# A change to a kernel

A Trainium2 kernel in Tile. Each change is traced through the code before it is run; then its result is given, and at the end why.

## The inputs

From the reference program:

~~~python
D_MODEL = 1024
BATCH = 1
SEQ = 1024
DEPTH = 1
N_META = 16
GLA_WIDTH = D_MODEL // 2
GLA_HEADS = 4
GLA_DV = GLA_WIDTH // GLA_HEADS
GLA_DK = GLA_DV // 2
GLA_QK = GLA_HEADS * GLA_DK
GATE_RANK = 16
GATE_NORM = 16.0
CHUNK = 64
SUB = 16
CONV_CH = D_MODEL - GLA_WIDTH
CONV_K = 3
D_FF = 4 * D_MODEL
EPS = 1e-6
PROJ_SIZES = (GLA_QK, GLA_QK, GLA_WIDTH, GLA_WIDTH, GATE_RANK, CONV_CH, CONV_CH, CONV_CH)
PROJ_WIDTH = 2 * GLA_QK + 2 * GLA_WIDTH + GATE_RANK + 3 * CONV_CH
kernel_name = "hymba_gla_shortconv_block"
_first_inputs = setup_inputs
_narrow_inputs = setup_inputs
_drawn_inputs = setup_inputs
def setup_inputs(seed: int = 0) -> dict:
    key = jax.random.key(seed)
    ks = jax.random.split(key, 14)
    n = jax.random.normal
    return {
        'x': n(ks[0], (BATCH, SEQ, D_MODEL), jnp.float32),
        'meta_tokens': n(ks[1], (N_META, D_MODEL), jnp.float32),
        'norm_mix_w': 1.0 + 0.01 * n(ks[2], (DEPTH, D_MODEL), jnp.float32),
        'w_in': n(ks[3], (DEPTH, D_MODEL, PROJ_WIDTH), jnp.float32) * D_MODEL ** -0.5,
        'w_gate_up': n(ks[4], (DEPTH, GATE_RANK, GLA_QK), jnp.float32) * GATE_RANK ** -0.5,
        'b_gate': 0.1 * n(ks[5], (DEPTH, GLA_QK), jnp.float32),
        'gla_norm_w': 1.0 + 0.01 * n(ks[6], (DEPTH, GLA_DV), jnp.float32),
        'conv_w': n(ks[7], (DEPTH, CONV_K, CONV_CH), jnp.float32) * CONV_K ** -0.5,
        'w_out': n(ks[8], (DEPTH, D_MODEL, D_MODEL), jnp.float32) * D_MODEL ** -0.5,
        'norm_mlp_w': 1.0 + 0.01 * n(ks[9], (DEPTH, D_MODEL), jnp.float32),
        'w_up': n(ks[10], (DEPTH, D_MODEL, D_FF), jnp.float32) * D_MODEL ** -0.5,
        'w_down': n(ks[11], (DEPTH, D_FF, D_MODEL), jnp.float32) * D_FF ** -0.5,
        'norm_final_w': 1.0 + 0.01 * n(ks[12], (D_MODEL,), jnp.float32),
    }
def setup_inputs(seed=0):
    import zlib
    import numpy as np
    out = dict(_first_inputs(seed))
    spreads = {}
    factors = {'norm_mix_w': 4.48,
     'b_gate': 3.429,
     'gla_norm_w': 8.0,
     'norm_mlp_w': 7.164,
     'norm_final_w': 5.758}
    for name, (base, spread) in spreads.items():
        noise = np.random.default_rng([zlib.crc32(name.encode()), seed]).standard_normal(out[name].shape)
        drawn = base * np.exp(spread * noise) if base else spread * noise
        out[name] = jnp.asarray(drawn.astype(out[name].dtype))
    for name, factor in factors.items():
        out[name] = (out[name] * factor).astype(out[name].dtype)
    return out
def setup_inputs(seed=0):
    out = dict(_narrow_inputs(seed))
    wider = {'norm_mix_w': 3.26, 'gla_norm_w': 12.0, 'norm_mlp_w': 7.97, 'norm_final_w': 6.48}
    for name, times in wider.items():
        mean = out[name].mean()
        out[name] = (mean + times * (out[name] - mean)).astype(out[name].dtype)
    return out
def setup_inputs(seed=0):
    import zlib
    import numpy as np
    out = dict(_drawn_inputs(seed))
    spreads = {}
    factors = {}
    for name, (base, spread) in spreads.items():
        noise = np.random.default_rng([zlib.crc32(name.encode()), seed]).standard_normal(out[name].shape)
        drawn = base * np.exp(spread * noise) if base else spread * noise
        out[name] = jnp.asarray(drawn.astype(out[name].dtype))
    for name, factor in factors.items():
        out[name] = (out[name] * factor).astype(out[name].dtype)
    return out
~~~

## The kernel

This version passes the check below. Parts that the changes do not touch are left out, as marked.

~~~python
# ... lines 1 to 4 stand in the diff
from concourse.masks import make_identity
from concourse._compat import with_exitstack
F32 = mybir.dt.float32
F32R = mybir.dt.float32r
BF16 = mybir.dt.bfloat16
I32 = mybir.dt.int32
AF = mybir.ActivationFunctionType
ALU = mybir.AluOpType
PSUM = bass.MemoryType.PSUM
P = 128
D = 1024
T = 1024
NMETA = 16
KT = D // P
HALF = 512
DFF = 4096
EPS = 1e-6
CQ, CK, CV, CG, CR, CB, CC, CX = 0, 256, 512, 1024, 1536, 1552, 2064, 2576
LEVELS = [64, 32, 16, 8, 4, 2, 1]
@with_exitstack
def block_kernel(ctx: ExitStack, tc, x, meta, nmix, w_in, wgu, bgate, gnorm, conv_w,
# ... lines 26 to 29 left out
    def mul(eng, o, a, b):
        eng.tensor_tensor(o, a, b, op=ALU.mult)
    const = ctx.enter_context(tc.tile_pool(name="const", bufs=1))
    units = ctx.enter_context(tc.tile_pool(name="units", bufs=1))
    wp = ctx.enter_context(tc.tile_pool(name="wp", bufs=8))
    dram = ctx.enter_context(tc.tile_pool(name="dram", bufs=1, space=bass.MemoryType.DRAM))
    nc.scalar.preload_act_table_set("natural_log_exp_and_others")
    ident = const.tile([P, P], F32, name="ident")
    make_identity(nc, ident)
    ones = const.tile([P, P], F32, name="ones")
    nc.vector.memset(ones, 1.0)
    onesv = const.tile([P, P], F32R, name="onesv")
    nc.vector.memset(onesv.bitcast(F32), 1.0 / 128.0)
# ... lines 43 to 50 left out
    def slot(i, part, nm, n=HALF):
# ... lines 52 to 55 left out
        return (wp.tile(shape, F32R, tag="whi", name=f"wh_{nm}"), wp.tile(shape, F32R, tag="wlo", name=f"wl_{nm}"))
    def raw_tile(shape, nm):
        return wp.tile(shape, F32, tag="raw", name=f"wr_{nm}", bufs=3)
    def split(src, hl, eng=None):
        hi = nc.scalar.copy(hl[0], src)
        return hi, sub(eng or nc.vector, hl[1], src, hl[0].bitcast(F32))
    last_pow, last_sq = [None], [None]
    def rstd_of(pool, xt, junk, n, nm):
# ... lines 64 to 66 left out
        nc.gpsimd.tensor_scalar(ssq[:n], ssq[:n], 1.0 / D, EPS, op0=ALU.mult, op1=ALU.add)
        last_pow[0] = nc.gpsimd.tensor_tensor(rs[:n], ssq[:n], mhalf[:n], op=ALU.pow)
        return rs
    def split_evac(ps, uh, ul):
        hi = nc.scalar.copy(uh, ps)
        return hi, sub(nc.vector, ul, ps, uh.bitcast(F32))
    def queue_after(later, earlier):
# ... lines 74 to 79 stand in the diff
        return t
    def load_rows(w, c0, nm):
        out_ = []
        for a in range(4):
            raw = raw_tile([P, 2, HALF], f"{nm}{a}")
            nc.sync.dma_start(raw, w[a * 256:(a + 1) * 256, c0:c0 + HALF].rearrange("(a p) m -> p a m", p=P))
            for b in range(2):
                hl = pair(f"{nm}{a}{b}", [P, HALF])
                split(raw[:, b, :], hl)
                out_.append(hl)
        return out_
    with ExitStack() as p1:
        pm = p1.enter_context(tc.tile_pool(name="pm1", bufs=3, space=PSUM))
        pg = p1.enter_context(tc.tile_pool(name="pg1", bufs=1, space=PSUM))
        gp = p1.enter_context(tc.tile_pool(name="gp", bufs=1))
        def load_cols(w, c0, nm):
            out_ = []
            for a in range(2):
                raw = raw_tile([P, 4, 256], f"{nm}{a}")
                nc.sync.dma_start(raw, w[a * 512:(a + 1) * 512, c0:c0 + 256].rearrange("(a p) m -> p a m", p=P))
                for b in range(2):
                    hl = pair(f"{nm}{a}{b}", [P, 2, 256])
                    split(raw[:, 2 * b:2 * b + 2, :], hl)
                    out_.append(hl)
            return out_
        vo = p1.enter_context(tc.tile_pool(name="vo", bufs=8))
        vm = gp.tile([P, HALF], F32, name="vm")
# ... lines 107 to 112 left out
        OFF = (NMETA, 0)
        NP = (HALF + NMETA) // 2
        hnm = gp.tile([P, KT * 32 + 96], F32R, name="hnm")
        v = []
        with tc.tile_pool(name="st", bufs=2) as st:
            xts, xss = {}, {}
            def load_x(t):
                n = NMETA if t == "m" else P
                xts[t] = st.tile([P, D], F32, tag="xt", name=f"xt_{t}", bufs=3)
                nc.sync.dma_start(xts[t][:n], meta if t == "m" else x[t * P:(t + 1) * P, :])
            def norm(t, act=None, dve=None):
                n = NMETA if t == "m" else P
                xt = xts.pop(t)
                xs = st.tile([P, D], F32, tag="xs", name=f"xs_{t}")
                rs = rstd_of(st, xt[:n], xs[:n], n, f"a{t}")
                if act is not None:
                    queue_after(last_sq[0], act)
                for i in range(2):
                    c = slice(i * HALF, (i + 1) * HALF)
                    last_xs[0] = nc.vector.scalar_tensor_tensor(xs[:n, c], xt[:n, c], rs[:n], wbc[:n, c],
                                                                op0=ALU.mult, op1=ALU.mult)
                    if dve is not None:
                        queue_after(last_xs[0], dve)
                xss[t] = xs
            def transposes(t):
                xs = xss.pop(t)
                if t == "m":
                    pt = pm.tile([P, KT, NMETA], F32, tag="pm", name="ptm")
                    for k in range(KT):
                        nc.tensor.transpose(pt[:, k, :], xs[:NMETA, k * P:(k + 1) * P], ident[:NMETA, :NMETA])
                    nc.vector.memset(hnm[:, KT * 32:].bitcast(F32), 0.0)
                    hv = hnm[:, 0:KT * 32].rearrange("p (k m) -> p k m", m=32)
                    split_evac(pt, hv[:, :, 0:16], hv[:, :, 16:32])
                    for g in range(2):
                        uh, ul = hn[0][g]
                        split_evac(pt[:, 4 * g:4 * g + 4, :], uh[:, :, 0:NMETA], ul[:, :, 0:NMETA])
                    return
                h, o = divmod(t, 4)
                for g in range(2):
                    if o == 0:
                        hn[h][g] = unit(2 * h + g, f"hn{h}{g}", HALF + OFF[h])
                    uh, ul = hn[h][g]
                    pt = pm.tile([P, 4, P], F32, tag="pm", name=f"pt_{t}_{g}")
                    for k in range(4):
                        nc.tensor.transpose(pt[:, k, :], xs[:, (4 * g + k) * P:(4 * g + k + 1) * P], ident)
                    c = slice(OFF[h] + o * P, OFF[h] + (o + 1) * P)
                    hl = split_evac(pt, uh[:, :, c], ul[:, :, c])
# ... lines 160 to 162 left out
            def load_wv(a):
                raw = raw_tile([P, 2, HALF], f"v{a}")
                nc.sync.dma_start(raw, w_in[a * 256:(a + 1) * 256, CV:CV + HALF].rearrange("(a p) m -> p a m", p=P))
                for b in range(2):
# ... lines 167 to 170 left out
                    wv.append(hl)
                return lo
            v_ps = {}
            def v_part(t, ks):
# ... lines 175 to 177 left out
                for k in ks:
                    uh, ul = hn[t // 4][k // 4]
                    c = slice(OFF[t // 4] + (t % 4) * P, OFF[t // 4] + (t % 4 + 1) * P)
# ... lines 181 to 185 left out
                if ks[-1] == KT - 1:
                    vt = vo.tile([P, HALF], F32, tag="vo", name=f"v_{t}")
                    nc.scalar.copy(vt, ps)
                    v.append(vt)
            def v_meta():
                ps = pm.tile([P, HALF], F32, tag="pm", name="vm")
                meta_rows(ps, wv)
                nc.scalar.copy(vm, ps)
            load_x(0)
            wbc = load_bc(st, nmix, "wmix_bc")
# ... lines 196 to 218 left out
            for t in range(2, 7):
                load_x(t + 3) if t + 3 < 8 else None
                v_part(t, range(5))
                transposes(t + 1)
                if t == 3:
                    transposes("m")
# ... lines 225 to 231 stand in the diff
            pcs = [pm.tile([P, HALF], F32, tag="pm", name=f"pp_{nm}{i}") for i in range(2 if n == NP else 1)]
            for k in range(KT):
                wh, wl = wt[k // 2]
                uh, ul = hn[h][k // 4]
                sh = wh[:, k % 2, m * P:(m + 1) * P]
                sl = wl[:, k % 2, m * P:(m + 1) * P]
                for i, (a, b) in enumerate(((sh, uh), (sh, ul), (sl, uh))):
                    for j, ps in enumerate(pcs):
                        nc.tensor.matmul(ps[:, 0:n], a, b[:, k % 4, o + j * n:o + (j + 1) * n],
                                         start=(k == 0 and i == 0), stop=(k == KT - 1 and i == 2))
            if n == NP:
                return [ps[:, 0:n] for ps in pcs]
            return pcs[0]
        with ExitStack() as p1b:
            ga = p1b.enter_context(tc.tile_pool(name="ga", bufs=2))
            ct = p1b.enter_context(tc.tile_pool(name="ct", bufs=6))
            wgu2 = gp.tile([P, 256], F32, name="wgu2")
            nc.gpsimd.memset(wgu2, 0.0)
            nc.sync.dma_start(wgu2[0:16], wgu)
            nc.sync.dma_start(wgu2[16:32], wgu)
            with nc.allow_non_contiguous_dma(reason="small per-channel vectors"):
                bg = gp.tile([P, 2], F32, name="bg")
                nc.sync.dma_start(bg, bgate.rearrange("o (a p) -> p (o a)", p=P))
                gw = gp.tile([P, 1], F32, name="gw")
                nc.sync.dma_start(gw, gnorm.rearrange("o p -> p o"))
                cw = gp.tile([P, 3, 4], F32, name="cw")
                nc.sync.dma_start(cw, conv_w.rearrange("k (a p) -> p k a", p=P))
# ... lines 259 to 261 left out
            for s in LEVELS[2:]:
                m = gp.tile([P, 64], F32, name=f"mask{s}")
# ... lines 264 to 268 left out
                masks.append(m)
            hsel = gp.tile([P, P + 2], F32, name="hsel")
            late(nc.gpsimd.memset(hsel, 0.0))
            nc.gpsimd.memset(hsel[0:64, 2:3], 1.0)
            nc.gpsimd.memset(hsel[64:128, 3:4], 1.0)
            qtb = [gp.tile([P, 2, 256], F32, name=f"qtb{i}") for i in range(2)]
            ktb = [gp.tile([P, 2, HALF], F32, name=f"ktb{i}") for i in range(2)]
            qeb = gp.tile([P, 2, HALF], F32, name="qeb")
            for t in ktb:
                late(nc.gpsimd.memset(t, 0.0))
# ... lines 279 to 289 stand in the diff
            wg = []
            for a in range(2):
                w = wp.tile([P, 4, P], F32R, tag=("whi", "wlo")[a], name=f"wg{a}")
                nc.gpsimd.memset(w.bitcast(F32), 0.0)
# ... lines 294 to 307 stand in the diff
                mn = ct.tile([P, HALF + NMETA], F32, tag="ct", name=f"mn_{p}{h}")[:, 0:n]
                w = n // len(zs)
                for i, z in enumerate(zs):
                    c = slice(i * w, (i + 1) * w)
                    nc.scalar.activation(az[:, c], z, AF.Abs, bias=bg[:, p:p + 1])
                    nc.vector.tensor_scalar(mn[:, c], z, bg[:, p:p + 1], 0.0, op0=ALU.add, op1=ALU.min)
                nc.scalar.activation(az, az, AF.Exp, scale=-1.0)
                nc.scalar.activation(az, az, AF.Ln, bias=1.0)
                sub(nc.vector, mn, mn, az)
                o = bT[h][:, p]
# ... lines 318 to 324 stand in the diff
                pss = [pm.tile([P, HALF], F32, tag="pm", name=f"gr{h}{i}")[:, 0:n] for i in range(np_)]
                for k in range(KT):
                    for j, u in enumerate(hn[h][k // 4]):
                        for i in range(np_):
                            nc.tensor.matmul(pss[i], wg[k // 4][:, k % 4, :], u[:, k % 4, i * n:(i + 1) * n],
# ... lines 330 to 341 stand in the diff
            abuf = gp.tile([P, NC, 2, 2, P], F32, name="abuf")
            late(nc.gpsimd.memset(abuf, 0.0))
            def meta_k():
                st_ = []
                for p in range(2):
                    bm = bT[0][:, p, 0:NMETA]
                    dm = ga.tile([P, 16], F32, tag="dm", name=f"dm{p}")
                    sub(nc.vector, dm, bm[:, 15:16].broadcast_to([P, 16]), bm)
                    nc.scalar.activation(dm, dm, AF.Exp, scale=1.0 / 16)
                    kd = ga.tile([P, P], F32, tag="kdm", name=f"kdm{p}")
                    nc.vector.memset(kd[:, 32:], 0.0)
                    mul(nc.vector, kd[:, 0:16], kT[0][:, p, 0:NMETA], dm)
                    mul(nc.vector, kd[:, 16:32], kT[0][:, p, 0:NMETA], dm)
                    st_.append(kd)
                return st_
            def meta_h(st_):
                pk = pg.tile([P, HALF], F32, tag="pk", name="pkvm")
                kts = []
                for p in range(2):
                    pt = pg.tile([P, P], F32, tag="pa", name=f"pktm{p}", bufs=2)
                    nc.tensor.transpose(pt, st_[p], ident)
                    kt = ga.tile([P, P], F32, tag="ktm", name=f"ktm{p}")
                    nc.vector.tensor_copy(kt, pt)
                    kts.append(kt)
                for p in range(2):
                    nc.tensor.matmul(pk[:, p * 256:(p + 1) * 256], kts[p], vm[:, p * 256:(p + 1) * 256],
                                     start=True, stop=True)
                for p in range(2):
                    hh = ga.tile([P, P], F32, tag=f"H{p}", name=f"H{p}m", bufs=5)
                    nc.vector.tensor_copy(hh[0:64], pk[0:64, p * 256:p * 256 + P])
                    nc.vector.tensor_copy(hh[64:128], pk[64:128, p * 256 + P:p * 256 + 256])
                    H[p].append(hh)
            def half_steps(h):
                sl = slice(OFF[h], OFF[h] + HALF)
                B, Q, K = bT[h][:, :, sl], qT[h], kT[h][:, :, sl]
                chunks = lambda ap: ap.rearrange("q p (c t) -> q p c t", t=P)
                t = {}
                def dtile(nm):
                    return ga.tile([P, 2, HALF], F32, tag="d", name=f"{nm}_{h}", bufs=3)
                def q_state():
                    e = dtile("eb")
                    nc.scalar.activation(e, B, AF.Exp, scale=1.0 / 16)
                    mul(nc.vector, qeb, Q, e)
                    t["el"] = ga.tile([P, 2, NC], F32, tag="el", name=f"el_{h}")
                    nc.scalar.copy(t["el"], chunks(e)[:, :, :, P - 1])
                def k_state():
                    d = t["kd"] = dtile("kd")
                    sub(nc.gpsimd, chunks(d), chunks(B)[:, :, :, P - 1:P].broadcast_to([P, 2, NC, P]), chunks(B))
                    nc.scalar.activation(d, d, AF.Exp, scale=1.0 / 16)
                    mul(nc.gpsimd, d, K, d)
                def diag_mul():
                    t["qk"] = dtile("qk")
                    mul(nc.gpsimd, t["qk"], Q, K)
                def diag():
                    pd = pg.tile([P, NC, P], F32, tag="pk", name=f"pd_{h}")
                    for c in range(NC):
# ... lines 398 to 403 stand in the diff
                                                  pd[:, c, 0:4].unsqueeze(2).broadcast_to([P, 4, P]))
                def k_transpose(i):
                    pt = pg.tile([P, 2, 2, P], F32, tag="pk", name=f"pkt_{h}_{i}")
# ... lines 407 to 414 stand in the diff
                    for p in range(2):
# ... lines 416 to 438 stand in the diff
                    for c in range(NC):
                        for p in range(2):
                            for r in range(2):
# ... lines 442 to 449 stand in the diff
                                nc.scalar.copy(a[r0:r0 + s, :, :, r0 + s:r0 + 2 * s], pa[r0:r0 + s, :, :, bl * s:(bl + 1) * s])
                        else:
                            m = masks[li - 2].bitcast(I32).rearrange("p (n s) -> p n s", s=s)
                            nc.vector.copy_predicated(
                                a.rearrange("q c p (n t s) -> q (c p) n t s", t=2, s=s)[:, :, :, 1, :],
                                m.unsqueeze(1).broadcast_to([P, 2 * NC, 64 // s, s]),
                                pa.rearrange("q c p (n s) -> q (c p) n s", s=s))
                po, sp = {}, {}
                def output(i):
                    for r in range(2):
                        po[i, r] = pg.tile([P, 2, 2, P], F32, tag="po", name=f"po_{h}{i}{r}", bufs=2)
                    for c in range(2):
                        cc = 2 * i + c
                        for p in range(2):
                            for r in range(2):
                                rr = slice(r * 64, r * 64 + 64)
                                nc.tensor.matmul(po[i, r][:, c, p, :], H[p][NC * h + cc][rr], qeb[rr, p, cc * P:(cc + 1) * P],
                                                 start=(c == 0 and p == 0), stop=False)
                    for c in range(2):
                        cc = 2 * i + c
                        for p in range(2):
                            for r in range(2):
                                hd = 2 * p + r
                                nc.tensor.matmul(po[i, r][:, c, p, :], v[NC * h + cc][:, hd * P:(hd + 1) * P],
                                                 abuf[:, cc, p, r, :], start=False, stop=(c == 1 and p == 1))
                def square(i, r):
                    of = po[i, r].rearrange("q c p t -> q (c p t)")
                    sq = pg.tile([P, HALF], F32, tag="pa", name=f"sq_{h}{i}{r}", bufs=2)
# ... lines 478 to 556 stand in the diff
                    wsg = [load_cols(w_in, CG, "g0")]
# ... lines 558 to 571 stand in the diff
            for h in range(2):
                for j in range(4):
                    ps = proj(wsg[j // 2], j % 2, h, f"g{j}{h}")
                    sg = ct.tile([P, HALF + 2], F32, tag="ct", name=f"sg{j}{h}")
                    ins = nc.scalar.activation(sg[:, 0:HALF], ps, AF.Silu)
                    queue_after(ins, last_exp[0])
                    sgs[j] = sg
                yu[h] = [unit(2 * h, f"y{h}0"), unit(2 * h + 1, f"y{h}1")]
                for j in range(4):
                    y = sgs[j][:, 0:HALF]
                    for i in range(2):
                        y2 = y.rearrange("q (i c t) -> q i c t", i=2, t=P)[:, i]
                        mul(nc.vector, y2, yn[h, i, j % 2][:, :, j // 2, :], y2)
                    split_evac(y, yu[h][0][0][:, j, :], yu[h][0][1][:, j, :])
                    split_evac(yc[j][h], yu[h][1][0][:, j, :], yu[h][1][1][:, j, :])
    pools.append(ctx.enter_context(tc.tile_pool(name="units2", bufs=1, reuse_waits="tile")))
    pm = {t: ctx.enter_context(tc.tile_pool(name=f"pm2{t}", bufs=4, space=PSUM, reuse_waits="tile")) for t in "ab"}
    def bank(tag, nm):
        return pm[tag].tile([P, HALF], F32, tag=tag, name=nm)
    def plus(eng, o, a, b):
        return eng.tensor_tensor(o, a, b, op=ALU.add)
# ... lines 593 to 604 left out
    def up_load(g):
        raws = []
        for kk in range(2):
            raw = raw_tile([P, 4, 256], f"up{g}{kk}")
            nc.sync.dma_start(raw, w_up[kk * 512:(kk + 1) * 512, g * 256:(g + 1) * 256].rearrange("(a p) m -> p a m", p=P))
            raws.append(raw)
# ... lines 611 to 626 left out
    up_stack = ExitStack()
# ... lines 628 to 646 left out
    def put(g, z, p=None):
        nc.vector.scalar_tensor_tensor(z, z, 0.0, z, op0=ALU.max, op1=ALU.mult)
        if p:
            store(g, p, z)
    def up_first(g):
        e1 = ps3.tile([P, HALF], F32, tag="e1", name=f"e1_{g}", bufs=2)
        pa, pb = banks[g] = bank("a", f"ua{g}"), bank("b", f"ub{g}")
        up_prod(g, "1", pa, True)
        nc.scalar.copy(e1, pa)
        up_prod(g, "2", pb, True)
        plus(nc.vector, e1, pb, e1)
        put(g, e1, "1")
        z11[g] = e1
    raws = {}
    with tc.tile_pool(name="p2", bufs=1, reuse_waits="tile") as p2:
# ... lines 662 to 668 left out
        def w_out_tile(n, t):
            h, o = divmod(t, 4)
            ps = bank("ba"[n], f"mo{n}{t}")
            c = slice(o * P, (o + 1) * P)
            mm3(ps, lambda k: (yu[h][k // 4][0][:, k % 4, c], yu[h][k // 4][1][:, k % 4, c]), lambda k: wo[k], KT, True)
            return ps
        def residual(n, t, ps, ht):
# ... lines 676 to 678 left out
            mul(nc.vector, xs, ht, wbc[:, n * HALF:(n + 1) * HALF])
# ... lines 680 to 682 left out
            if n == 0:
                nc.gpsimd.tensor_scalar(sq, sq, 1.0 / D, EPS, op0=ALU.mult, op1=ALU.add)
                sq0[t] = sq
            else:
                nc.gpsimd.tensor_scalar(sq, sq, 1.0 / D, sq0[t], op0=ALU.mult, op1=ALU.add)
                nc.gpsimd.tensor_tensor(rs2[:, t:t + 1], sq, mone, op=ALU.pow)
            return xs
        def transposes(n, t, xs):
            pt = bank("ab"[n], f"pt2_{n}_{t}").rearrange("p (k c) -> p k c", c=P)
            for k in range(4):
                nc.tensor.transpose(pt[:, k, :], xs[:, k * P:(k + 1) * P], ident)
            return pt
# ... lines 695 to 697 left out
        def b_ops(n, t, pt):
            h, o = divmod(t, 4)
            if n == 0 and h == 0:
# ... lines 701 to 703 left out
                nc.scalar.copy(f, pt)
                split(f, cols("1", o))
            elif n == 0:
# ... lines 707 to 709 left out
                sub(nc.vector, f, pt, b11f[o])
                split(f, cols("5", o))
            elif h == 0:
# ... lines 713 to 715 left out
                nc.scalar.copy(f, pt)
                split(f, cols("2", o))
            else:
# ... lines 719 to 721 left out
                sub(nc.vector, t2, pt, t1f[o])
                split(t2, cols("6", o))
                split(pt, cols("3", o))
# ... lines 725 to 732 left out
        xts, prev = {}, None
        for i in range(3):
            xts[seq[i]] = load_x(*seq[i])
        for i, nt in enumerate(seq):
# ... lines 737 to 743 left out
            if prev is not None:
                b_ops(*prev, transposes(*prev, xs))
# ... lines 746 to 748 left out
            prev = nt
# ... lines 750 to 752 left out
        b_ops(*prev, transposes(*prev, xs))
# ... lines 754 to 756 left out
    with tc.tile_pool(name="p3", bufs=1, reuse_waits="tile") as p3:
        raws[2] = up_load(2)
        hp = ctx.enter_context(tc.tile_pool(name="hp", bufs=1, side="right", reuse_waits="tile"))
        hres = []
        def load_h(pool, ts):
            for t in ts:
                ht = pool.tile([P, D], F32, name=f"h{t}")
                nc.sync.dma_start(ht, hD[t])
                hres.append(ht)
        for g in range(NG):
# ... lines 767 to 770 left out
            def evac(ps, nm):
                e = p3.tile([P, HALF], F32, tag="e", name=f"{nm}_{g}", bufs=NE)
                evacs.append(nc.scalar.copy(e, ps))
# ... lines 774 to 776 left out
            pa, pb = banks.pop(g)
            pc = bank("b", f"uc{g}")
            up_ready(g + 1, "12" if g else "")
            up_prod(g, "6", pa, False)
            ev = evac(pa, "ev")
# ... lines 782 to 785 left out
            up_prod(g, "7", pa, False)
            ew = evac(pa, "ew")
            up_ready(g + 1, "7")
            plus(nc.gpsimd, ew, ew, e5)
            put(g, ew, "4")
            up_prod(g, "3", pc, False)
            plus(nc.vector, ev, pc, ev)
            put(g, ev)
# ... lines 794 to 801 left out
            up_prod(g, "4", pa, False)
            e4 = p3.tile([P, HALF], F32, tag="e", name=f"e4_{g}", bufs=NE)
            nc.scalar.activation(e4, pa, AF.Relu)
            put(g, e4, "2")
# ... lines 806 to 809 left out
    with tc.tile_pool(name="p4", bufs=1, reuse_waits="tile") as p4:
# ... lines 811 to 814 left out
        quads = {"B": [free[0], free[4], free[8], free[10], free[12]],
                 "A": [free[1], free[5], free[9], free[11], free[13]]}
        cnt = {"A": 0, "B": 0}
        def quad(side, nm):
            i, part = quads[side][cnt[side] % 5]
            cnt[side] += 1
            return slot(i, part, f"{side}{nm}").bitcast(F32)
# ... lines 822 to 825 left out
        def b_load(c, kk, j):
            q = quad("B", f"{c}{kk}{j}")
            w = w_down[c * 1024:(c + 1) * 1024, j * HALF:(j + 1) * HALF]
            nc.sync.dma_start(q, w.rearrange("(g k p) m -> k p g m", k=2, p=P)[kk])
            return q
        def prep(c):
            nm = f"{c}"
            def emit(p, a, b, n):
# ... lines 834 to 839 left out
                for t in range(4):
                    hl = pair(f"d{nm}{p}{t}", [P, 4, P])
                    split(a[:, :, t * P:(t + 1) * P], hl)
                    av.append(hl)
# ... lines 844 to 847 left out
            yield emit("1", a1, b11, 0)
# ... lines 849 to 855 left out
            yield emit("2", a2, b21, 1)
            t2 = quad("B", f"t{nm}")
            sub(nc.vector, b11, b12, b11)
            yield emit("5", a5, b11, 2)
            a7 = a_load(c, "7")
            sub(nc.vector, t2, b22, b11)
            yield emit("6", a6, t2, 3)
            a3 = a_load(c, "3")
            sub(nc.vector, b12, b22, b12)
            yield emit("7", a7, b12, 4)
            a4 = a_load(c, "4")
            sub(nc.vector, b21, b21, t2)
            yield emit("3", a3, b22, 5)
            yield emit("4", a4, b21, 6)
        def down_prod(ps, av, u, t, start):
            mm3(ps, lambda k: (av[t][0][:, k, :], av[t][1][:, k, :]), lambda k: (u[0][:, k, :], u[1][:, k, :]), 4, start)
        def stages():
            for c in range(4):
                for n, o in enumerate(prep(c)):
                    yield c, D_ORDER[n], o
        ssq = {}
        def square(t, n, add):
# ... lines 878 to 880 left out
            if t in ssq:
                nc.gpsimd.tensor_scalar(q, q, 1.0 / D, ssq[t], op0=ALU.mult, op1=ALU.add)
                nc.gpsimd.tensor_tensor(q, q, mhalf, op=ALU.pow)
                for m in (1 - n, n):
                    xs = p4.tile([P, HALF], F32, tag="xs", name=f"of_{t}{m}", bufs=4)
                    ms = slice(m * HALF, (m + 1) * HALF)
                    i = nc.vector.scalar_tensor_tensor(xs, hres[t][:, ms], q, wbc[:, ms], op0=ALU.mult, op1=ALU.mult)
                    if add is not None:
                        queue_after(i, add)
# ... lines 890 to 893 left out
        st = stages()
        cur = next(st)
        pa, pc, late = [None] * 4, [None] * 4, []
        while cur is not None:
# ... lines 898 to 901 left out
            for t in range(4):
# ... lines 903 to 910 left out
                add = None
                o = {"1": h11, "2": h11, "6": h12, "5": h22, "7": h22, "3": h12, "4": h21}[p]
                tt = t + 4 if p in "574" else t
                add = nc.vector.scalar_tensor_tensor(o, ps, rs2[:, tt:tt + 1], o, op0=ALU.mult, op1=ALU.add)
# ... lines 915 to 920 left out
def kernel(**inputs):
# ... lines 922 to 930 left out
    for name in names:
# ... lines 932 to 935 left out
        args.append(nc.dram_tensor(f"in_{name}", a.shape, mybir.dt.from_np(a.dtype), kind="ExternalInput").ap())
    args.append(nc.dram_tensor("out_0", (T, D), F32, kind="ExternalOutput").ap())
# ... lines 938 to 941 left out
~~~

## The check

Each version is built for the chip and then run in the instruction-level simulator with its race detector on. The run must end, and the outputs must be finite and agree with the reference within bounds. A version can fail by a data race, a semaphore race, a deadlock, NaN or inf, wrong values, a read of memory that it has not written, or a refusal by the build. The simulator fills memory that was never written with NaN and refuses most reads of bytes that still belong to an earlier tile. Tile gives a tile its slot at its first write; tiles of one tag take their slots in the order in which the code first writes them, while other ready work may be reordered; a deadlock over slots is found when the kernel is built.

## Change 1, to the kernel above

~~~diff
--- before.py
+++ after.py
@@ -1,4 +1,4 @@
-from contextlib import ExitStack
+from contextlib import ExitStack, contextmanager
 import concourse.bass as bass
 import concourse.tile as tile
 from concourse import mybir
@@ -74,6 +74,17 @@
         tc.add_manual_dep(later.ins, earlier.ins.name,
                           mybir.DependencyInfo(mybir.DependencyClass.NoSync, mybir.DependencyReason.DATA),
                           reason="queue order")
+    queue_last = {}
+    @contextmanager
+    def ordered():
+        n = len(nc.cur_bb.bb.instructions)
+        yield
+        for i in nc.cur_bb.bb.instructions[n:]:
+            prev = queue_last.get(i.engine)
+            if prev is not None:
+                tc.add_manual_dep(i, prev, mybir.DependencyInfo(mybir.DependencyClass.NoSync, mybir.DependencyReason.DATA),
+                                  reason="queue order")
+            queue_last[i.engine] = i.name
     def load_bc(pool, row, nm):
         t = pool.tile([P, D], F32, tag="wbc", name=nm)
         nc.sync.dma_start(t, row.broadcast_to([P, D]))
@@ -225,7 +236,7 @@
                 v_part(t, range(5, KT))
                 norm(t + 2) if t + 2 < 8 else None
             v_meta()
-            wq = load_cols(w_in, CQ, "q")
+            wk = load_cols(w_in, CK, "k")
             v_part(7, range(KT))
         def proj(wt, m, h, nm, meta=False):
             n, o = (NP, 0) if meta and h == 0 else (HALF, OFF[h])
@@ -279,11 +290,6 @@
             NQ = 6
             qT, kT, bT = zip(*[[gp.tile([P, 2, HALF + (nm != "q") * OFF[h]], F32, tag="qkb", name=f"{nm}T{h}", bufs=NQ)
                                 for nm in "qkb"] for h in range(2)])
-            wk = load_cols(w_in, CK, "k")
-            for p in range(2):
-                for h in range(2):
-                    ps = proj(wq, p, h, f"q{p}{h}")
-                    nc.scalar.mul(qT[h][:, p], ps, 0.125)
             wr = raw_tile([P, KT, 16], "gr")
             with nc.allow_non_contiguous_dma(reason="16 columns"):
                 nc.sync.dma_start(wr, w_in[:, CR:CR + 16].rearrange("(k p) m -> p k m", p=P))
@@ -294,14 +300,16 @@
                 nc.scalar.copy(w[:, :, 0:16], wr[:, 4 * a:4 * a + 4])
                 sub(nc.vector, w[:, :, 16:32], wr[:, 4 * a:4 * a + 4], w[:, :, 0:16].bitcast(F32))
                 wg.append(w)
-            for p in range(2):
-                for h in range(2):
-                    ps = proj(wk, p, h, f"k{p}{h}", True)
-                    if h == 0:
-                        for i in range(2):
-                            nc.scalar.copy(kT[0][:, p, i * NP:(i + 1) * NP], ps[i])
-                    else:
-                        nc.scalar.copy(kT[1][:, p], ps)
+            wq = load_cols(w_in, CQ, "q")
+            def k_proj(p, h):
+                ps = proj(wk, p, h, f"k{p}{h}", True)
+                if h == 0:
+                    for i in range(2):
+                        nc.scalar.copy(kT[0][:, p, i * NP:(i + 1) * NP], ps[i])
+                else:
+                    nc.scalar.copy(kT[1][:, p], ps)
+            def q_proj(p, h):
+                nc.scalar.mul(qT[h][:, p], proj(wq, p, h, f"q{p}{h}"), 0.125)
             def gates(zs, p, h):
                 n = HALF + OFF[h]
                 az = ct.tile([P, HALF + NMETA], F32, tag="ct", name=f"az_{p}{h}")[:, 0:n]
@@ -318,7 +326,7 @@
                 for c, e in ([(0, NMETA)] if h == 0 else []) + [(c, c + P) for c in range(OFF[h], n, P)]:
                     nc.vector.tensor_tensor_scan(o[:, c:e], ones[:, :e - c], mn[:, c:e], 0.0,
                                                  op0=ALU.mult, op1=ALU.add)
-            for h in range(2):
+            def gate_input(h):
                 np_ = 2 - h
                 n = (HALF + OFF[h]) // np_
                 g2 = ct.tile([P, HALF + NMETA], F32, tag="ct", name=f"g2_{h}")
@@ -330,12 +338,15 @@
                                              start=(k == 0 and j == 0), stop=(k == KT - 1 and j == 1))
                 for i in range(np_):
                     nc.scalar.copy(g2[:, i * n:(i + 1) * n], pss[i])
-                for p in range(2):
-                    zs = [pg.tile([P, HALF], F32, tag="pa", name=f"z{p}{h}{i}", bufs=2)[:, 0:n] for i in range(np_)]
-                    for i in range(np_):
-                        nc.tensor.matmul(zs[i], wgu2[:, p * P:(p + 1) * P], g2[:, i * n:(i + 1) * n],
-                                         start=True, stop=True)
-                    gates(zs, p, h)
+                return g2
+            def gate(g2, p, h):
+                np_ = 2 - h
+                n = (HALF + OFF[h]) // np_
+                zs = [pg.tile([P, HALF], F32, tag="pa", name=f"z{p}{h}{i}", bufs=2)[:, 0:n] for i in range(np_)]
+                for i in range(np_):
+                    nc.tensor.matmul(zs[i], wgu2[:, p * P:(p + 1) * P], g2[:, i * n:(i + 1) * n],
+                                     start=True, stop=True)
+                gates(zs, p, h)
             H = [[], []]
             yn, last_exp = {}, [None]
             NC = 4
@@ -398,6 +409,9 @@
                         for p in range(2):
                             nc.tensor.matmul(pd[:, c, :], t["qk"][:, p, c * P:(c + 1) * P],
                                              hsel[:, 2 - 2 * p:2 - 2 * p + P], start=(p == 0), stop=(p == 1))
+                    t["pd"] = pd
+                def diag_put():
+                    pd = t["pd"]
                     for c in range(NC):
                         nc.vector.copy_predicated(abuf[:, c].rearrange("q p r t -> q (p r) t"),
                                                   ident.bitcast(I32).unsqueeze(1).broadcast_to([P, 4, P]),
@@ -407,8 +421,10 @@
                     for c in range(2):
                         for p in range(2):
                             nc.tensor.transpose(pt[:, c, p, :], t["kd"][:, p, (2 * i + c) * P:(2 * i + c + 1) * P], ident)
+                    t["pkt"] = pt
+                def k_put(i):
                     t["kdt", i] = ga.tile([P, 2, 2, P], F32, tag="kdt", name=f"kdt_{h}_{i}")
-                    nc.scalar.copy(t["kdt", i], pt)
+                    nc.scalar.copy(t["kdt", i], t["pkt"])
                 def state(c):
                     ci = NC * h + c
                     pk = pg.tile([P, 2, P], F32, tag="pk", name=f"pkv_{ci}")
@@ -416,23 +432,31 @@
                         for r in range(2):
                             nc.tensor.matmul(pk[r * 64:r * 64 + 64, p, :], t["kdt", c // 2][:, c % 2, p, r * 64:r * 64 + 64],
                                              v[ci][:, (2 * p + r) * P:(2 * p + r + 1) * P], start=True, stop=True)
+                    t["pkv"] = pk
+                def state_put(c):
+                    ci = NC * h + c
+                    pk = t["pkv"]
                     for p in range(2):
                         hh = ga.tile([P, P], F32, tag=f"H{p}", name=f"H{p}_{ci}", bufs=5)
                         nc.vector.scalar_tensor_tensor(hh, H[p][ci], t["el"][:, p, c:c + 1], pk[:, p, :],
                                                        op0=ALU.mult, op1=ALU.add)
                         H[p].append(hh)
-                def level(li):
+                def v5(ap, s):
+                    return ap.rearrange("q p (n t s) -> q p n t s", t=2, s=s)
+                def decay(li):
                     s = LEVELS[li]
-                    v5 = lambda ap: ap.rearrange("q p (n t s) -> q p n t s", t=2, s=s)
-                    d = v5(dtile(f"d{s}"))
-                    b = v5(B)
+                    d = t["d", li] = v5(dtile(f"d{s}"), s)
+                    b = v5(B, s)
                     ref = b[:, :, :, 0, s - 1:s].broadcast_to([P, 2, 256 // s, s])
                     sub(nc.gpsimd, d[:, :, :, 1, :], b[:, :, :, 1, :], ref)
                     sub(nc.gpsimd, d[:, :, :, 0, :], ref, b[:, :, :, 0, :])
                     nc.scalar.activation(d, d, AF.Exp, scale=1.0 / 16)
-                    mul(nc.vector, v5(ktb[li % 2])[:, :, :, 0, :], v5(K)[:, :, :, 0, :], d[:, :, :, 0, :])
+                def level(li):
+                    s = LEVELS[li]
+                    d = t["d", li]
+                    mul(nc.vector, v5(ktb[li % 2], s)[:, :, :, 0, :], v5(K, s)[:, :, :, 0, :], d[:, :, :, 0, :])
                     mul(nc.vector, qtb[li % 2].rearrange("q p (n s) -> q p n s", s=s),
-                        v5(Q)[:, :, :, 1, :], d[:, :, :, 1, :])
+                        v5(Q, s)[:, :, :, 1, :], d[:, :, :, 1, :])
                 def scores(li):
                     s = LEVELS[li]
                     pas = [pg.tile([P, NC, 2, 64], F32, tag="pa", name=f"pa{s}_{h}{r}", bufs=2) for r in range(2)]
@@ -442,8 +466,11 @@
                                 rr = slice(r * 64, r * 64 + 64)
                                 nc.tensor.matmul(pas[r][:, c, p, :], ktb[li % 2][rr, p, c * P:(c + 1) * P],
                                                  qtb[li % 2][rr, p, c * 64:(c + 1) * 64], start=True, stop=True)
+                    t["pa"] = pas
+                def scores_put(li):
+                    s = LEVELS[li]
                     for r in range(2):
-                        a, pa = abuf[:, :, :, r, :], pas[r]
+                        a, pa = abuf[:, :, :, r, :], t["pa"][r]
                         if s >= 32:
                             for bl in range(64 // s):
                                 r0 = bl * 2 * s
@@ -478,79 +505,127 @@
                     nc.scalar.activation(sq, of, AF.Square)
                     sp[i, r] = [ct.tile([P, HALF], F32R, tag=f"s{x}", name=f"s{x}_{h}{i}{r}", bufs=1) for x in "hl"]
                     split_evac(sq, *sp[i, r])
+                def mean(i, r):
+                    ms = t["ms", r] = pg.tile([P, HALF], F32, tag="pa", name=f"ms_{h}{i}{r}", bufs=2)
+                    nc.tensor.matmul(ms, onesv, sp[i, r][0], start=True, stop=False)
+                    nc.tensor.matmul(ms, onesv, sp[i, r][1], start=False, stop=True)
                 def norm_out(i, r):
                     of = po[i, r].rearrange("q c p t -> q (c p t)")
-                    ms = pg.tile([P, HALF], F32, tag="pa", name=f"ms_{h}{i}{r}", bufs=2)
-                    nc.tensor.matmul(ms, onesv, sp[i, r][0], start=True, stop=False)
-                    nc.tensor.matmul(ms, onesv, sp[i, r][1], start=False, stop=True)
                     y = vo.tile([P, 2, 2, P], F32, tag="vo", name=f"yn_{h}{i}{r}")
                     yf = y.rearrange("q c p t -> q (c p t)")
+                    ms = t["ms", r]
                     nc.scalar.activation(yf, ms, AF.Ln, bias=epst)
                     last = nc.scalar.activation(yf, yf, AF.Exp, scale=-0.5)
                     nc.vector.scalar_tensor_tensor(yf, of, gw, yf, op0=ALU.mult, op1=ALU.mult)
                     yn[h, i, r] = y
                     last_exp[0] = last
                 st = lambda f, *a: (lambda: f(*a))
-                front = [st(k_state), st(diag_mul), st(level, 0), st(k_transpose, 0), st(k_transpose, 1)]
-                side = {0: [st(diag)], 1: [st(q_state), st(state, 0)], 2: [st(state, 1)],
-                        3: [st(state, 2)], 4: [] if h else [st(state, 3)], 5: [], 6: []}
+                L = range(2)
+                pe = {0: [st(k_transpose, 0)], 1: [st(k_transpose, 1)], 2: [st(diag)]}
+                pe.update({3 + li: [st(scores, li)] for li in range(7)})
+                for c in range(NC - h):
+                    pe[4 + c].append(st(state, c))
+                rest = {n: [] for n in range(17)}
+                rest[0] += [st(decay, 1)]
+                rest[1] += [st(k_put, 0), st(level, 0), st(q_state)]
+                rest[2] += [st(k_put, 1), st(decay, 2), st(level, 1)]
+                rest[3] += [st(diag_put), st(decay, 3)]
                 for li in range(7):
-                    if li < 6:
-                        front.append(st(level, li + 1))
-                    front += [st(scores, li)] + side[li]
-                back = []
-                for i in range(2):
-                    back += [st(output, i), st(square, i, 0), st(norm_out, i, 0), st(square, i, 1), st(norm_out, i, 1)]
-                return front, back
-            km = meta_k()
-            (f0, b0), (f1, b1) = half_steps(0), half_steps(1)
-            mixed = []
-            for i in range(5):
-                mixed += [*b0[2 * i:2 * i + 2], f1[i]]
-            steps = f0[:5] + [lambda: meta_h(km)] + f0[5:] + mixed + f1[5:] + b1
-            done = [0]
-            def gla_to(frac):
-                while done[0] < min(frac, 1) * len(steps):
-                    steps[done[0]]()
-                    done[0] += 1
+                    rest[4 + li].append(st(scores_put, li))
+                    if li < 5:
+                        rest[4 + li].append(st(level, li + 2))
+                    if li < 3:
+                        rest[4 + li].append(st(decay, li + 4))
+                for c in range(NC - h):
+                    rest[5 + c].append(st(state_put, c))
+                for i in L:
+                    n = 10 + 2 * i
+                    pe[n] = [st(output, i)]
+                    rest[n + 1] += [st(square, i, r) for r in L]
+                    pe[n + 1] = [st(mean, i, r) for r in L]
+                    rest[n + 2] += [st(norm_out, i, r) for r in L]
+                return [k_state, diag_mul, st(decay, 0)], pe, rest
+            first, pe, rest = zip(*[half_steps(h) for h in range(2)])
+            START = (0, 10)
+            slots = [0]
+            def slot_rest():
+                for h in range(2):
+                    for f in rest[h].get(slots[0] - START[h], []):
+                        f()
+            def slot_pe():
+                for h in range(2):
+                    for f in pe[h].get(slots[0] - START[h], []):
+                        f()
+                slots[0] += 1
+                if slots[0] == 2:
+                    meta_h(km)
+                if slots[0] == START[1]:
+                    for f in first[1]:
+                        f()
+            with ordered():
+                k_proj(0, 0)
+                k_proj(1, 0)
+                g2 = gate_input(0)
+                k_proj(0, 1)
+                gate(g2, 0, 0)
+                k_proj(1, 1)
+                gate(g2, 1, 0)
+                g2 = gate_input(1)
+            wcc = load_cols(w_in, CC, "cc0")
+            with ordered():
+                q_proj(0, 0)
+                km = meta_k()
+                gate(g2, 0, 1)
+                q_proj(1, 0)
+                gate(g2, 1, 1)
+                for f in first[0]:
+                    f()
+            def product(put, *a, **k):
+                with ordered():
+                    ps = proj(*a, **k)
+                    slot_rest()
+                    put(ps)
+                    slot_pe()
             yc = [[None, None] for _ in range(4)]
-            wcc = load_cols(w_in, CC, "cc0")
-            step = 0
             for jj in range(2):
                 wcx = load_cols(w_in, CX + jj * 256, f"cx{jj}")
+                if jj == 0:
+                    for p in range(2):
+                        product(lambda ps: nc.scalar.mul(qT[1][:, p], ps, 0.125), wq, p, 1, f"q{p}1")
                 cs_, u_, ycp = {}, {}, {}
+                def put_c(ps):
+                    u = cs_[m, h] = ct.tile([P, HALF + NMETA], F32, tag="ct", name=f"cs{jj}{m}{h}")
+                    if h == 0:
+                        nc.scalar.copy(u[:, 0:NP - 14], ps[0][:, 14:])
+                        nc.scalar.copy(u[:, NP - 14:HALF + 2], ps[1])
+                    else:
+                        nc.scalar.copy(u[:, 2:HALF + 2], ps)
+                def put_x(ps):
+                    u = u_[m, h] = cs_[m, h]
+                    if h == 0:
+                        mul(nc.vector, u[:, 0:NP - 14], ps[0][:, 14:], u[:, 0:NP - 14])
+                        mul(nc.vector, u[:, NP - 14:HALF + 2], ps[1], u[:, NP - 14:HALF + 2])
+                    else:
+                        mul(nc.vector, u[:, 2:HALF + 2], ps, u[:, 2:HALF + 2])
+                        nc.vector.tensor_copy(u[:, 0:2], u_[m, 0][:, HALF:HALF + 2])
+                    y = cs_[m, h] = ct.tile([P, HALF + NMETA], F32, tag="ct", name=f"y{j}{h}")
+                    nc.scalar.mul(y[:, 0:HALF], u[:, 0:HALF], cw[:, 0, j:j + 1])
+                    for kk in (1, 2):
+                        nc.vector.scalar_tensor_tensor(y[:, 0:HALF], u[:, kk:kk + HALF], cw[:, kk, j:j + 1],
+                                                       y[:, 0:HALF], op0=ALU.mult, op1=ALU.add)
+                def put_b(ps):
+                    if m == 0:
+                        ycp[h] = gp.tile([P, 2, HALF], F32, tag="qkb", name=f"yc{j}{h}", bufs=NQ)
+                    yc[j][h] = ycp[h][:, m]
+                    mul(nc.vector, yc[j][h], ps, cs_[m, h][:, 0:HALF])
                 for m in range(2):
                     for h in range(2):
-                        ps = proj(wcc, m, h, f"cc{jj}{m}{h}", True)
-                        u = cs_[m, h] = ct.tile([P, HALF + NMETA], F32, tag="ct", name=f"cs{jj}{m}{h}")
-                        if h == 0:
-                            nc.scalar.copy(u[:, 0:NP - 14], ps[0][:, 14:])
-                            nc.scalar.copy(u[:, NP - 14:HALF + 2], ps[1])
-                        else:
-                            nc.scalar.copy(u[:, 2:HALF + 2], ps)
-                        step += 1
-                        gla_to(step / 24)
+                        product(put_c, wcc, m, h, f"cc{jj}{m}{h}", True)
                 wcb = load_cols(w_in, CB + jj * 256, f"cb{jj}")
                 for m in range(2):
                     j = 2 * jj + m
                     for h in range(2):
-                        ps = proj(wcx, m, h, f"cx{j}{h}", True)
-                        u = cs_[m, h]
-                        if h == 0:
-                            mul(nc.vector, u[:, 0:NP - 14], ps[0][:, 14:], u[:, 0:NP - 14])
-                            mul(nc.vector, u[:, NP - 14:HALF + 2], ps[1], u[:, NP - 14:HALF + 2])
-                        else:
-                            mul(nc.vector, u[:, 2:HALF + 2], ps, u[:, 2:HALF + 2])
-                            nc.vector.tensor_copy(u[:, 0:2], u_[m, 0][:, HALF:HALF + 2])
-                        u_[m, h] = u
-                        y = ct.tile([P, HALF + NMETA], F32, tag="ct", name=f"y{j}{h}")
-                        nc.scalar.mul(y[:, 0:HALF], u[:, 0:HALF], cw[:, 0, j:j + 1])
-                        for kk in (1, 2):
-                            nc.vector.scalar_tensor_tensor(y[:, 0:HALF], u[:, kk:kk + HALF], cw[:, kk, j:j + 1],
-                                                           y[:, 0:HALF], op0=ALU.mult, op1=ALU.add)
-                        cs_[m, h] = y
-                        step += 1
-                        gla_to(step / 24)
+                        product(put_x, wcx, m, h, f"cx{j}{h}", True)
                 if jj == 0:
                     wcc = load_cols(w_in, CC + 256, "cc1")
                 else:
@@ -558,14 +633,7 @@
                 for m in range(2):
                     j = 2 * jj + m
                     for h in range(2):
-                        ps = proj(wcb, m, h, f"cb{j}{h}")
-                        if m == 0:
-                            ycp[h] = gp.tile([P, 2, HALF], F32, tag="qkb", name=f"yc{j}{h}", bufs=NQ)
-                        yc[j][h] = ycp[h][:, m]
-                        mul(nc.vector, yc[j][h], ps, cs_[m, h][:, 0:HALF])
-                        step += 1
-                        gla_to(step / 24)
-            gla_to(2)
+                        product(put_b, wcb, m, h, f"cb{j}{h}")
             yu = [[None, None], [None, None]]
             wsg.append(load_cols(w_in, CG + 256, "g1"))
             sgs = {}
~~~

### Trace

1. The diff by hunk.
- Import, plus `ordered()`: each instruction traced in such a block gets a NoSync edge from the previous one on its engine.
- `wk` is loaded before `v_part(7)`; `wq` is loaded after `wg`. Tags whi/wlo/raw.
- `k_proj`, `q_proj`, `gate_input` and `gate` become functions. Tags pm, pa, ct, qkb.
- `diag`, `k_transpose`, `state`, `level` and `scores` are split from their `_put`/`decay` parts. Tags pk (1 buffer), pa (2), d (3), kdt, H.
- `mean` is split from `norm_out`; a slot table holds `pe` and `rest`, with `START = (0, 10)`.
- `product` runs proj, `slot_rest`, put, `slot_pe`.

2. Slot count. Two q products come first, then 12 per `jj`: slots 0 to 25. Slots 0-1 are q, 2-5 c, 6-9 x, 10-13 b, and then again. The last entry of half 1 is `rest[14]`, at slot 24, so nothing is left unexecuted. `first[1]` runs at the end of slot 9, when `slots[0] == START[1]`.

3. New names. `km` is set before the first `product`. `put_c`, `put_x` and `put_b` read `m`, `h`, `j` when called, and each call is immediate; `slot_rest` has its own `h`. `t["pd"]`, `t["pkt"]`, `t["pa"]`, `t["ms", r]` are each set in a `pe` step one slot before the `rest` step that reads them. For pairs (mean in `pe[11]`, norm_out in `rest[12]`) the key is `r`, so both survive. These close.

4. Weight slots. Live whi tiles are wk 4 + wg 1 + wq 4 = 9 against 8 buffers. Does the ninth block? The splits of `load_cols` are outside `ordered()`, so they carry no queue edge and do not hold back `k_proj`; wk is released after `k_proj(1, 1)`, and the wg tile after `gate_input(1)`. It closes.

5. Tag pk, one buffer, first trips. Slot 0: pkt_0. Slot 1: `k_put(0)`, then pkt_1, then `meta_h` with pkvm. `k_put(1)` is traced in slot 2, after the matmul that needs its release. `k_put(1)` is a ScalarE copy; its queue predecessor is slot 1's `nc.scalar.mul(qT[1]...)`, which needs only slot 1's proj. It does not wait on `meta_h`, so pkvm gets its bank. Then pd waits on VectorE copies of `meta_h`, which are earlier. No cycle.

6. Tag d, three buffers, half 0. `first[0]` writes kd, qk, d64: all three. Slot 0 `decay(1)` needs a fourth. Who releases one?
- `level(0)` in slot 1 reads d64 on VectorE.
- No VectorE work precedes it in slot 0 or in slot 1 before it, apart from the earlier gates and `meta_k`, and it needs d64's Exp, K and Q. So it runs while `decay(1)` waits.
- d32 takes that slot, eb takes kd's after `k_transpose(1)`, and d16 takes eb's.

Half 0 passes, provided a tile may take any free slot, which the printed documentation of slot allocation gives.

7. Tag d, half 1: is it the same at slot 10? At the end of slot 9 `first[1]` writes kd1, qk1 and d64_1; half 0's last d tile is released by `level(6)` in slot 8. All three buffers are now held. Releases:
- kd1 after `k_transpose(1)`, `pe[1]`, slot 11.
- qk1 after `diag`, `pe[2]`, slot 12.
- d64_1 after `level(0)`, `rest[1]`, slot 11.

Slot 10 `rest[0] += [st(decay, 1)]`: two `nc.gpsimd` subs, the first write of d32_1, wait for a slot; then `nc.scalar.activation(d, d, AF.Exp, ...)`.

8. What now stands before `level(0)` of half 1? In slot 11 `slot_rest` runs `for h in range(2)`, so half 0's `rest[11]` comes first: `rest[n + 1] += [st(square, i, r) for r in L]` with n = 10. `square` does `nc.scalar.activation(sq, of, AF.Square)` and `split_evac`, that is `nc.scalar.copy` and `sub(nc.vector, ...)`. Then half 1 runs `k_put(0)`, `level(0)`, `q_state`.
- By `ordered()`, the VectorE muls of `level(0)` follow the VectorE subs of the squares.
- Those subs need the ScalarE Square.
- The ScalarE Square follows, on ScalarE's chain, the Exp of half 1's `decay(1)` from slot 10.
- That Exp needs d32_1, which needs a d slot.

So d64_1 cannot be released before d32_1 has been allocated.

9. Do the other two releases open the ring? kd1: `k_transpose(1)` on TensorE writes pkt_1 into the single pk buffer, held by pkt_0 from slot 10 until `k_put(0)`. `k_put(0)` is a ScalarE copy in slot 11, behind that same Exp. Half 0's `mean` also precedes it on TensorE and needs the squares. qk1: `diag` is a slot later on TensorE, behind `k_transpose(1)`. All three holders wait for the Exp. The ring is closed on every schedule, because its edges are either data or the added queue edges: a deadlock over slots.

10. Tags pa, sh and sl. `square(0, 1)` needs the single sh buffer, read by `mean(0, 0)`, which is traced later; `mean(0, 0)` needs the first square, sq_00's bank and, by the order of first writes in tag pa, the `AF.Square` of `square(0, 1)`, which does not need sh, so TensorE reaches it. At slot 13 `scores(0)` of half 1 waits for `norm_out(1, r)` in slot 14; those ScalarE steps do not need slot 14's proj. These close.

11. Shared `qeb`. Half 0's `output(1)` is `pe[12]`, slot 12, and reads `qeb[rr, p, cc * P:...]` for cc = 2, 3. Half 1's `q_state` is `rest[1]` at slot 11: `mul(nc.vector, qeb, Q, e)` overwrites the whole single buffer one slot before. The trace order makes this well ordered but wrong: half 0's chunks 2 and 3 would use half 1's queries. `abuf` escapes this: `diag_put` of half 1 is at slot 13, after that read.

12. Tags qkb, vo, po. yc's first tile at slot 10 follows half 0's release of q, k and b by slot 8. yn at slot 12 follows `output(0)` at slot 10, the last reader of v[0] and v[1]. po at slot 12 follows `norm_out(0, r)`. No trouble.

13. Weighing. There are two faults. The overwritten `qeb` would give finite wrong values, but only in a run. The slot ring of steps 7 to 9 is met while the kernel is built and does not depend on timing. The forecast is a deadlock over tag d at half 1's `decay(1)`; had the schedule gone through, wrong values would follow.

Verdict before the run: it deadlocks (chance of passing: 3 in 100).

### Result

The version deadlocked.

~~~text
DeadlockException: Deadlock detected!
Tile wh_cx100_2053 (needed by I-2055, InstTensorCopy from kernel.py::60) is waiting for a slot of tag 'whi' of pool 'wp' (bufs=8); all of that tag's slots are held by wh_cb000_1463, wh_cb001_1467, wh_cb010_1473, wh_cb011_1477, wh_cc100_1779, wh_cc101_1783, wh_cc110_1789, wh_cc111_1793.
Tile wr_cb11_2378 (needed by I-2379, InstDMACopy from kernel.py::110) is waiting for a slot of tag 'raw' of pool 'wp' (bufs=3); all of that tag's slots are held by wr_cb10_2368, wr_cx10_2051, wr_cx11_2061.
Tile d32_1_1824 (needed by I-1825, InstTensorTensor from kernel.py::29) is waiting for a slot of tag 'd' of pool 'ga' (bufs=3); all of that tag's slots are held by d64_1_1773, kd_1_1767, qk_1_1771.
Tile y01h_2950 (needed by I-2956, InstTensorCopy from kernel.py::71) is waiting for a slot of tag 's1h' of pool 'units' (bufs=1); all of that tag's slots are held by hn01h_131.
If the tiles on a line above must be live at the same time, raise bufs= for their tag or give some of them another tag.
  line 1006, in kernel: with tile.TileContext(nc) as tc:
~~~

## Trying a fix

Steps 7 to 9: d32_1_1824 finds d64_1_1773, kd_1_1767 and qk_1_1771 in tag 'd' (bufs=3). `decay(1)` must follow `level(0)` in trace order; this avoids another buffer. Step 11 also stands: half 1's `q_state` must follow half 0's second `output`, so slot 13.

~~~diff
--- before.py
+++ after.py
@@ -527,8 +527,7 @@
                     pe[4 + c].append(st(state, c))
                 rest = {n: [] for n in range(17)}
-                rest[0] += [st(decay, 1)]
-                rest[1] += [st(k_put, 0), st(level, 0), st(q_state)]
+                rest[1] += [st(k_put, 0), st(level, 0), st(decay, 1)]
                 rest[2] += [st(k_put, 1), st(decay, 2), st(level, 1)]
-                rest[3] += [st(diag_put), st(decay, 3)]
+                rest[3] += [st(diag_put), st(decay, 3), st(q_state)]
                 for li in range(7):
                     rest[4 + li].append(st(scores_put, li))
~~~

Each d tile now takes a buffer whose last reader is traced earlier: d32 after d64, d16 after kd, and in `rest[3]` d16, d8 and eb make exactly three. `qeb` is rewritten at slot 13, after the read at slot 12, and `el` still precedes `state_put(0)` in `rest[5]`. The remaining risk is a hidden ring in pa, pk or the later weight slots; those orders appear to close, so a pass is likely. Chance of passing: 85 in 100.

The patched version passed the check.

The run confirms the trace's ring; the patched version was not run on a chip. The patch cures the fault and gives up the early start of `decay(1)` and `q_state`. "`decay(1)` must follow `level(0)`" is too strong: with `q_state` moved as here, half 1's steps ahead of half 0's squares in slot 11 would, by the code, also free `d64`. The `q_state` move was not run alone, so its need rests on the code.

## Why change 1 failed

The deciding rule comes from the code and the message: a chain of queue and data edges may not put the last readers of all the tiles that hold a tag's slots behind the instruction that awaits one of them. The message's other three tiles wait behind this ring: the `cb0` weights, for one, are still to be read by the products of slots 12 and 13, which stand behind `mean` on TensorE. Before the change no such chain tied the engines, and each `level` wrote and read its own d tile before the next was traced. `qeb` was safe because half 0's `output` steps were all traced before half 1's `q_state`.

On a chip. The build stops while the instructions are being ordered, so no program exists and nothing reaches a chip.

The trace in hindsight. The forecast was right, and steps 7 to 9 decided it.

Step 5 says too little where the `nc.scalar.mul` "needs only slot 1's proj": on ScalarE it also follows slot 1's `q_state`, whose `eb` takes kd's buffer after `k_transpose(1)`. That does not wait on `meta_h` either, so the step's conclusion holds.

The result supports step 6's conclusion, since no half 0 tile of tag `d` is waiting.

Step 11's second fault was never reached by a run, because the build stopped first, but the code bears it out.

To carry over. When a change chains each engine's instructions in trace order, check for every tile that needs a full tag's slot whether the last readers of every tile that holds one of its slots come, by queue or data edges, behind the instruction that waits. Do it again where a second pipeline starts among the first one's steps, since half 0 got through alone here.
